# A change to a kernel

A Trainium2 kernel in raw Bass. Each change is traced through the code before it is run; then its result is given, and at the end why.

## The inputs

From the reference program:

~~~python
D_MODEL = 1024
BATCH = 1
SEQ = 1024
DEPTH = 1
CHUNK = 64
N_MIXERS = 3
N_HEADS = 16
HEAD_DIM = D_MODEL // N_HEADS
Q_BLOCK = 128
SG_CHUNK = 128
SG_WIDTH = D_MODEL
SG_GROUPS = 8
SG_GROUP_DIM = SG_WIDTH // SG_GROUPS
CONV_WIDTH = 31
D_FF = 4 * D_MODEL
N_A = (DEPTH + 2) // N_MIXERS
N_B = (DEPTH + 1) // N_MIXERS
N_C = DEPTH // N_MIXERS
EPS = 1e-6
D_MIX = D_MODEL
D_POOL = D_MIX // 4
POOL_WINDOWS = (2, 4, 8, 16)
N_POOL_GROUPS = len(POOL_WINDOWS)
POOL_GROUP = D_POOL // N_POOL_GROUPS
D_RWKV = D_MIX - D_POOL
HEAD_SIZE = 64
N_RWKV_HEADS = D_RWKV // HEAD_SIZE
D_DECAY_LORA = 64
D_AAA_LORA = 64
D_GATE_LORA = 128
D_RWKV_IN = 3 * D_RWKV + D_DECAY_LORA + D_AAA_LORA + D_GATE_LORA
D_IN = D_POOL + D_RWKV_IN
N_GROUPS = 4
EXPERTS_PER_GROUP = 8
N_EXPERTS = N_GROUPS * EXPERTS_PER_GROUP
TOP_K = 2
D_EXPERT = D_MODEL // 4
ROW_BLOCK = 128
LN_EPS = 1e-5
LNX_EPS = 64e-5
DEEPNORM_ALPHA = (2.0 * DEPTH) ** 0.25
DEEPNORM_BETA = (8.0 * DEPTH) ** -0.25
def setup_inputs(seed=0):
    out = dict(first_inputs(seed))
    for name, value in second_inputs(seed + 1).items():
        if name != "x":
            out[name + "_2"] = value
    return out
def setup_inputs(seed=0):
    import zlib
    import numpy as np
    out = dict(_drawn_inputs(seed))
    spreads = {}
    factors = {'norm_mix': 4.219,
     'fox_q_norm': 5.695,
     'fox_k_norm': 6.257,
     'a0_2': 4.622,
     'k_k_2': 23.644,
     'k_a_2': 3.193,
     'lnx_b_2': 28.92,
     'ln1_b_2': 3.768,
     'router_group_b_2': 4.998,
     'router_expert_b_2': 7.635,
     'ln2_b_2': 5.52,
     'w_up_2': 4.148,
     'lnx_g_2': 3.401}
    for name, (base, spread) in spreads.items():
        noise = np.random.default_rng([zlib.crc32(name.encode()), seed]).standard_normal(out[name].shape)
        drawn = base * np.exp(spread * noise) if base else spread * noise
        out[name] = __import__('jax').numpy.asarray(drawn.astype(out[name].dtype))
    for name, factor in factors.items():
        out[name] = (out[name] * factor).astype(out[name].dtype)
    return out
~~~

## The kernel

This version passes the check below. Parts that the changes do not touch are left out, as marked.

~~~python
from contextlib import ExitStack
import concourse.bass as bass
from concourse import mybir
F32 = mybir.dt.float32
BF16 = mybir.dt.bfloat16
I32 = mybir.dt.int32
U32 = mybir.dt.uint32
ALU = mybir.AluOpType
ACT = mybir.ActivationFunctionType
AX = mybir.AxisListType
P = 128
S = 1024
D = 1024
# ... lines 14 to 16 left out
HEADS = 16
# ... lines 18 to 30 left out
    def sb(self, name, shape, dt=F32):
        return self.stack.enter_context(self.nc.sbuf_tensor(f"{self.tag}_{name}", shape, dt))
    def ps(self, name, shape, dt=F32):
        return self.stack.enter_context(self.nc.psum_tensor(f"{self.tag}_{name}", shape, dt))
    def sem(self, name):
        handle = self.stack.enter_context(self.nc.semaphore(f"{self.tag}_{name}"))
        USED.append(handle)
        return handle
# ... lines 39 to 52 left out
def constants(nc, scope):
# ... lines 54 to 58 left out
    with Scope(nc, "cst") as c, nc.Block() as block:
        cleared = c.sem("cleared")
# ... lines 61 to 80 left out
        last = nc.tensor.matmul(pmod[:, m:m + 1], lhsT=acc[m // KT][:, (m % KT) * P:(m % KT + 1) * P],
                                rhs=ones[:, 0:1], start=True, stop=True)
# ... lines 83 to 86 left out
def first_columns_of_modulation(nc, dve, bank, cols, modc, finished):
    shift, scale = turned_rows(bank)
    bias, norm = KT, 7 * KT
# ... lines 90 to 97 left out
def modulation_columns(nc, dve, pmod, cols, n, modc, finished):
    bias, norm = KT + 3 * n * KT, KT + (6 + n) * KT
# ... lines 100 to 106 left out
def stage_norm_qkv(nc, x, cols1, w_ada, w_f, b_f, w_qkv, qk_gain, main, xres, modc, cols, silu, hT, wf, fb, ss, f_rows, gates, norm, gain, ident):
# ... lines 108 to 118 left out
    BLOCKS_OF = {"c11": (0, 0), "c22": (1, 1), "c21": (1, 0), "c12": (0, 1)}
    SQUARES = ("c11", "c22", "c21", "c12")
    with Scope(nc, "qkv") as s:
# ... lines 122 to 124 left out
        ps = s.ps("ps", [P, 8, NB])
# ... lines 126 to 167 left out
        with nc.Block() as block:
# ... lines 169 to 188 left out
            def _(pe):
                def product(c, i, name):
# ... lines 191 to 197 left out
                    t1, t2 = i * P, NB + i * P
# ... lines 199 to 214 left out
                def turn(r):
# ... lines 216 to 280 left out
            def _(act):
                def squares(c, i, name):
# ... lines 283 to 286 left out
                    t2, n2 = BLOCKS_OF[name]
# ... lines 288 to 329 left out
                for k in ON_ACT:
                    nc.scalar.activation(hT[:, k, :], hT[:, k, :], ACT.Identity, scale=modc[:, 0, 0, k:k + 1],
                                         bias=modc[:, 0, 1, k:k + 1]).then_inc(shifted_a, 1)
# ... lines 333 to 349 left out
            def _(dve):
# ... lines 351 to 370 left out
                def block_of(c, i, name):
                    t2, n2 = BLOCKS_OF[name]
# ... lines 373 to 377 left out
                def reduce_squares(c, i, name):
                    t2, n2 = BLOCKS_OF[name]
# ... lines 380 to 522 left out
        self.at = {}
    def add(self, *key):
        self.at[key] = len(self.at)
# ... lines 526 to 549 left out
def stage_attention(nc, x, xres, qkv, norm, gain, tail, f_rows, w_ada, w_o, silu, ada_acc, ident, ident16, future16):
    first = attention_turns()
    with Scope(nc, "att") as s:
# ... lines 553 to 560 left out
        wa = s.sb("wa", [P, 2, D])
        score = s.ps("score", [P, 4, NB])
        turn = s.ps("turn", [P, 2, NB])
# ... lines 564 to 578 left out
        with nc.Block() as block:
# ... lines 580 to 755 left out
            def _(act):
# ... lines 757 to 775 left out
                def exps(g, h):
# ... lines 777 to 779 left out
                    nc.scalar.activation(logits[g % 2][:, h, 0:(i + 1) * P], logits[g % 2][:, h, 0:(i + 1) * P], ACT.Exp,
                                         scale=-1.0, bias=nmax[:, g % 4, h, last:last + 1],
# ... lines 782 to 803 left out
            def _(pool):
                def stage(p):
                    for w in range(2):
                        heads = slice(w * HEADS + 2 * p, w * HEADS + 2 * p + 2)
# ... lines 808 to 825 left out
def finish_pass(nc, dve, C, gate, xres, t1, ended, base, copied):
# ... lines 827 to 832 left out
    def row(c, t, n, from_step):
        cs = slice(n * NB, (n + 1) * NB)
        dve.wait_ge(ended, from_step)
        scaled = step(nc.vector.tensor_tensor(c, c, gate[:, cs], ALU.mult))
# ... lines 837 to 866 left out
def stage_out_mlp(nc, main, tail, early, w1, w2, w_head, xres, ada_acc, b_ada, cols, modc, gates, ones, ident):
# ... lines 868 to 872 left out
    with Scope(nc, "mlp") as s:
# ... lines 874 to 878 left out
        ps = s.ps("ps", [P, 8, NB])
# ... lines 880 to 918 left out
        up, down, taken, part, squared = s.sem("up"), s.sem("down"), s.sem("taken"), s.sem("part"), s.sem("squared")
# ... lines 920 to 974 left out
        with nc.Block() as block:
# ... lines 976 to 1018 left out
            def _(pe):
# ... lines 1020 to 1024 left out
                def out_product(q, name):
# ... lines 1026 to 1028 left out
                    t1, t2 = 2 * q, 2 * q + 1
# ... lines 1030 to 1033 left out
                    rows, cols_of = {"m1": (main[:, t1, 0:NB], WO11), "m2": (main[:, t1, NB:D], WO21), "m5": (OS1, OT1),
# ... lines 1035 to 1102 left out
                def down_product(g, j, name):
                    t1, t2 = ((2 * (g % 2) + e) * P for e in range(2))
# ... lines 1105 to 1108 left out
                    T, S = down_sum[j % 2][0:3], down_sum[j % 2][3]
# ... lines 1110 to 1174 left out
            def _(act):
# ... lines 1176 to 1192 left out
                def take_h(half, c):
                    act.wait_ge(turned, half * KT + c + 1)
                    b = turn_bank(c) if half else 4 + c % 4
                    nc.scalar.activation(hT[:, c, half * NB:(half + 1) * NB], ps[:, b, :], ACT.Identity,
                                         scale=modc[:, 1, 0, c:c + 1], bias=modc[:, 1, 1, c:c + 1]).then_inc(h_taken, 1)
# ... lines 1198 to 1240 left out
            def _(dve):
                def sums_of(n):
                    A11, A12, A21, A22 = (w1s[:, n % 2, k0:k0 + HK, f * P:(f + 1) * P]
                                          for f, k0 in ((0, 0), (0, HK), (1, 0), (1, HK)))
                    S = [sums[n % 2][:, i, :].rearrange("p (k f) -> p k f", k=HK) for i in range(4)]
# ... lines 1246 to 1296 left out
                def down_sums(g, j, i, x):
                    at = FPAIRS * g + j
                    T, S = down_sum[j % 2][0:3], down_sum[j % 2][3]
# ... lines 1300 to 1317 left out
                    else:
                        t1, t2 = ((2 * (g % 2) + e) * P for e in range(2))
# ... lines 1320 to 1450 left out
PAIRS = 6
HS = 64
NPAR = 10
MU_R, MU_K, MU_V, W0, A0, K_K, K_A, R_K, LNX_G, LNX_B = range(NPAR)
WIN = 64
WPAIRS = S // P // 2
LEVELS = 6
# ... lines 1458 to 1461 left out
class Steps:
    def __init__(self, sem, names):
        self.sem, self.names = sem, names.split()
    def at(self, i, name):
        return i * len(self.names) + self.names.index(name) + 1
class Early:
    def __init__(self, scope, par_all):
        self.par_all = par_all
        self.ws = scope.sb("ws", [P, 3, KT, P])
        self.up = scope.sb("up", [P, 3, P])
        self.gains = scope.sb("gains", [P, PAIRS * P])
        self.cst = scope.sb("cst", [P, 4 + LEVELS + 1, WIN])
        self.head_of = scope.sb("head_of", [P, 2])
        self.keep = scope.sb("keep", [P, 2 * P])
def stage_pool(nc, main, tail, early, head_cols, pool_w, inv_count, lora_in, gate, xres, y_dram, ident, pre, A):
# ... lines 1477 to 1479 left out
    with Scope(nc, "pool") as s:
# ... lines 1481 to 1484 left out
        ps = s.ps("ps", [P, 8, NB])
# ... lines 1486 to 1493 left out
        mm, copied, cleared, ended = s.sem("mm"), s.sem("copied"), s.sem("cleared"), s.sem("ended")
# ... lines 1495 to 1498 left out
        with nc.Block() as block:
            @block.sync
            def _(sp):
                sp.dma_start(hc[:], head_cols).then_inc(c_in, 16)
                sp.dma_start(pw[:], pool_w).then_inc(c_in, 16)
                sp.dma_start(ic[:], inv_count).then_inc(c_in, 16)
                sp.dma_start(pre.par_all[:], A["unit_cols"]).then_inc(pre_in, 16)
                sp.dma_start(pre.up[:], A["lora_up"][0]).then_inc(pre_in, 16)
# ... lines 1507 to 1509 left out
                sp.dma_start(pre.head_of[:], A["head_consts"]).then_inc(pre_in, 16)
# ... lines 1511 to 1553 left out
            def _(act):
                def take(half, n):
                    act.wait_ge(mm, place(half, n) + 1)
                    nc.scalar.copy(z[:, n, PAD + half * NB:PAD + (half + 1) * NB], ps[:, place(half, n), :]).then_inc(copied, 1)
                def scale_pooled(half, n):
                    i = 2 * half + POOLED.index(n)
                    act.wait_ge(pooled, i + 1)
                    nc.scalar.activation(mixed[:, n, half * NB:(half + 1) * NB], ps[:, i, :], ACT.Identity,
                                         scale=hc[:, 2 + n:3 + n]).then_inc(scaled, 1)
                for n in GROUP_ORDER:
                    take(0, n)
                for c in range(KT):
                    act.wait_ge(x_turned, c + 1)
                    nc.scalar.copy(xT[:, c, 0:NB], ps[:, 4 + c % 4, :]).then_inc(x_taken, 1)
# ... lines 1568 to 1570 left out
                nc.scalar.activation(lora_in[:, 1, :], lora_in[:, 1, :], ACT.Sigmoid).then_inc(bent, 1)
                act.wait_ge(lora, 4)
                nc.scalar.activation(lora_in[0:HS, 0, :], lora_in[0:HS, 0, :], ACT.Tanh).then_inc(bent, 1)
# ... lines 1574 to 1582 left out
            def _(dve):
# ... lines 1584 to 1618 left out
                nc.vector.memset(z[:, :, 0:PAD], 0.0).then_inc(cleared, 1)
                nc.vector.memset(acc[:, :, 0:PAD], 0.0).then_inc(cleared, 1)
                dve.wait_ge(ended, 15)
                dve.wait_ge(cleared, 2)
# ... lines 1623 to 1630 left out
def stage_rwkv(nc, ps, main, tail, early, pre, w_rkv, lora_up, ln_rows, lora_in, w_mix, ident):
    UT = 2 * P
    UNITS = PAIRS * WPAIRS
    NW = UT // WIN
    HALVES = P // WIN
    MID = WIN // 2 - 1
    TOP = LEVELS - 1
# ... lines 1638 to 1646 stand in the diff
        Z = s.sb("Z", [P, 3, UT + 1])
        rkv = s.sb("rkv", [P, 3, UT])
        R, K, V = (rkv[:, n, :] for n in range(3))
        T0, LW, L, LM, SA, AG, RK, KK, SQ, EP, EN, EX = (
            early[:, n * UT:(n + 1) * UT] for n in range(12))
        ends = s.sb("ends", [P, NW + 1])
# ... lines 1653 to 1659 stand in the diff
        KB = s.sb("KB", [P, 2, 2, P])
        tm = s.sb("tm", [P, 2, 3, P])
        GM = tail[:, 1536:2560].rearrange("p (h w n c) -> p h w n c", h=2, w=2, n=4)
        TI = tail[:, 0:256].rearrange("p (u c) -> p u c", u=4)
        TX = tail[:, 256:512].rearrange("p (u c) -> p u c", u=4)
# ... lines 1665 to 1675 left out
        mv = s.sb("mv", [P, 4, 2])
        rstd = s.sb("rstd", [P, 3, 4])
        def mixed(u):
            n = min(u, UNITS - 1)
            return mixT[:, 2 + n // WPAIRS, n % WPAIRS * UT:(n % WPAIRS + 1) * UT]
# ... lines 1681 to 1697 stand in the diff
        pe_y = Steps(s.sem("pe_norm"), "back")
        act_y = Steps(s.sem("act_norm"), "y_root n0 n1 n2 n3")
        dve_y = Steps(s.sem("dve_norm"), "s0 s1 s2 s3 a0 a1 a2 a3 y_eps y_inv y_nb y_out")
        pool_y = Steps(s.sem("pool_norm"), "y_g y_bv")
        pool_a = Steps(s.sem("pool_make"), "rk")
        def units():
            return [(2 * h + w, w, h) for h in range(2) for w in range(2)]
        def rows(e):
            return slice(e * WIN, (e + 1) * WIN)
        def heads(h):
            return slice(h * HS, (h + 1) * HS)
# ... lines 1709 to 1714 left out
        def wait(eng, steps, unit, name):
            if not (isinstance(unit, int) and unit < 0):
                eng.wait_ge(steps.sem, steps.at(unit, name))
        def each_unit(eng, body, around_last=None):
            for q in range(-1, UNITS + 1):
                last = q % WPAIRS == WPAIRS - 1
                nxt = q + 1 < UNITS
# ... lines 1722 to 1726 left out
        with nc.Block() as block:
            @block.sync
            def _(sp):
                for n in range(2):
                    sp.dma_start(main[:, :, D + n * NB:D + (n + 1) * NB], w_mix[n]).then_inc(mix_in, 16)
                for p in range(1, PAIRS):
                    for n in (1, 0, 2):
                        sp.wait_ge(pe_a.sem, pe_a.at((p - 1) * WPAIRS + WPAIRS - 1, "rkv"[n]))
                        sp.dma_start(ws[:, n, :, :], w_rkv[p][:, n, :, :]).then_inc(w_in[n], 16)
                        if n == 0:
                            sp.wait_ge(pe_a.sem, pe_a.at((p - 1) * WPAIRS + WPAIRS - 1, "g"))
                            sp.dma_start(up[:], lora_up[p]).then_inc(up_in, 16)
                sp.wait_ge(mix_in, 32)
                sp.wait_ge(pe_a.sem, pe_a.at(UNITS - 1, "g"))
                for n in range(2):
                    sp.dma_start(lora_in[:, n, :], ln_rows[n].partition_broadcast(P)).then_inc(rows_in, 16)
                sp.wait_ge(rows_in, 32)
            @block.tensor
            def _(pe):
                A_BANK, B_BANK = 6, 7
                def body(q, col, new_pair, prev, win, nxt):
# ... lines 1748 to 1760 stand in the diff
                        for k in range(KT):
                            last = nc.tensor.matmul(ps[:, B_BANK, 0:UT], lhsT=ws[:, 1, k, :], rhs=columns(k, slice(0, P)),
                                                    start=(k == 0), stop=(k == KT - 1))
                        last.then_inc(pe_a.sem, 1)
                    def project(n, halves):
# ... lines 1766 to 1768 left out
                        if 0 in halves:
# ... lines 1770 to 1772 left out
                                wait(pe, act_a, u, "a")
                            else:
                                wait(pe, act_a, u, "g")
                                if win:
                                    wait(pe, act_w, q, "aw1")
                        for at in halves:
                            k, half = at // 2, at % 2
                            for m in range(2):
                                last = nc.tensor.matmul(ps[heads(m), banks[half], 0:UT], lhsT=ws[heads(half), n, k, heads(m)],
                                                        rhs=columns(k, heads(half)), start=(k == 0), stop=(k == KT - 1))
                        if 2 * KT - 1 in halves:
                            last.then_inc(pe_a.sem, 1)
                    def gram(w):
                        for n in range(2):
                            at = (2 * w + n) * 2 * WIN
                            for i, h, e in quarters(w):
                                last = nc.tensor.matmul(ps[rows(e), 2 + h, at:at + 2 * WIN].rearrange("p (a b) -> p a b", a=2),
                                                        lhsT=KB[heads(h), w, 1 - n, rows(e)],
                                                        rhs=AR[heads(h), u % 2, :, w * P + e * WIN:w * P + (e + 1) * WIN],
                                                        start=True, stop=True)
# ... lines 1793 to 1803 stand in the diff
                                                     V[:, w * P:(w + 1) * P])):
                                last = nc.tensor.transpose(ps[:, w, n * P:(n + 1) * P], src, ident[:])
# ... lines 1806 to 1813 stand in the diff
                        wait(pe, act_w, y, "y1")
                        nc.tensor.matmul(ps[:, B_BANK, UT:2 * UT], lhsT=up[:, 2, :], rhs=lora_in[:, 1, bass.ds(col, UT)],
                                         start=True, stop=True).then_inc(pe_a.sem, 1)
                        project_keys()
                    if win:
                        wait(pe, act_w, q, "b3")
                        wait(pe, dve_w, q, "gk")
                        for i, w, h, e, to in crossed():
# ... lines 1822 to 1838 stand in the diff
                            project(2, range(0, 1))
                        if l == 4:
                            project(2, range(4, 8))
                        if l == 5:
                            if prev:
                                if nxt:
                                    wait(pe, dve_a, u, "n2")
                                elif win:
                                    wait(pe, dve_w, q, "bon")
# ... lines 1848 to 1862 left out
                    for l in range(1, LEVELS):
                        if win:
                            wait(pe, dve_w, q, f"ti{l - 1}")
# ... lines 1866 to 1868 left out
                            last.then_inc(pe_w.sem, 1)
                        between(l)
                        if win:
                            wait(pe, act_w, q, f"x{l}")
                            if l == 1:
                                wait(pe, act_w, q, "tx_1")
                            else:
                                wait(pe, dve_w, q, f"tx{l - 1}")
                            if l == TOP and nxt:
                                wait(pe, dve_a, u, "r_z")
# ... lines 1879 to 1885 left out
                            last.then_inc(pe_w.sem, 1)
                        behind(l)
                    project(2, range(13, 16))
                    if not win:
                        if nxt:
                            wait(pe, dve_a, u, "R")
                            for w in range(2):
                                last = gram(w)
                            last.then_inc(pe_a.sem, 1)
                        return
                    wait(pe, dve_w, q, f"tx{TOP}")
                    wait(pe, act_w, q, "aw1")
                    if prev:
                        wait(pe, dve_y, y, "y_out")
                    elif nxt:
                        wait(pe, dve_a, u, "n2")
                    for tile in range(2):
# ... lines 1903 to 1906 left out
                        last.then_inc(pe_w.sem, 1)
# ... lines 1908 to 1929 left out
                    def e_state(n):
# ... lines 1931 to 1933 left out
                        last.then_inc(pe_w.sem, 1)
                    def y_state(n):
                        for h in range(2):
                            last = nc.tensor.matmul(y_out(h, n // HALVES, n % HALVES), lhsT=QT[heads(h), n, :], rhs=ST[heads(h), n, :],
                                                    start=False, stop=True)
                        return last
                    if nxt:
                        wait(pe, act_a, u, "v")
                    else:
                        wait(pe, act_w, y, "y1")
                    y_from_v(0)
                    wait(pe, act_w, q, "gh0")
                    e_from_v(0)
                    wait(pe, act_w, q, "gh1")
                    for w in range(2):
                        for i, h, e in quarters(w):
# ... lines 1950 to 1956 stand in the diff
                            last = nc.tensor.matmul(ps[heads(h), e, w * HS:(w + 1) * HS], lhsT=GH[rows(e), i, 0, :],
                                                    rhs=tm[rows(e), w, 0, heads(h)], start=True, stop=True)
                    last.then_inc(pe_w.sem, 1)
                    y_from_h(0)
                    e_from_h(0).then_inc(pe_w.sem, 1)
                    wait(pe, act_w, q, "z")
# ... lines 1963 to 1985 stand in the diff
                        gram(1).then_inc(pe_a.sem, 1)
# ... lines 1987 to 1993 stand in the diff
                        wait(pe, act_w, UNITS - 1, "y1")
                        wait(pe, dve_w, UNITS - 1, "st3")
                        wait(pe, dve_y, (PAIRS - 1) * WPAIRS, "y_out")
# ... lines 1997 to 2003 stand in the diff
            def _(act):
                def body(q, col, new_pair, prev, win, nxt):
                    u, y = q + 1, q - 1
                    def make(*args, **kw):
                        if nxt:
                            nc.scalar.activation(*args, **kw).then_inc(act_a.sem, 1)
                    def copy(steps, dst, src):
                        nc.scalar.copy(dst, src).then_inc(steps.sem, 1)
                    def bank(b):
                        return ps[:, b, 0:UT]
                    def x_out(l):
                        if win:
                            wait(act, pe_w, q, f"x{l}")
                            if l == 1:
# ... lines 2018 to 2027 stand in the diff
                        copy(act_w, AW[:, 0:2, 0, :], ps[:, 0:2, 0:HS])
                        for e in range(2):
                            copy(act_w, AW[rows(1 - e), 2:4, 0, :], ps[rows(e), 0:2, HS:P])
                        for w in range(2):
                            for h in range(2):
                                nc.scalar.activation(tm[:, w, 0, heads(h)], ps[:, w, P + h * HS:P + (h + 1) * HS], ACT.Identity,
                                                     scale=n2[:, w, h:h + 1]).then_inc(act_w.sem, 1)
                        wait(act, dve_w, q, "tx0")
                        for e in range(2):
                            copy(act_w, TX[rows(1 - e), 2:4, :], XS[rows(e), 2:4, :])
                    if nxt:
                        wait(act, pe_a, u, "k")
                        copy(act_a, Z[:, 1, 1:], bank(7))
                        copy(act_a, mixed(u), ps[:, 7, UT:2 * UT])
                    if win:
                        wait(act, pe_w, q, "ak_v")
# ... lines 2044 to 2046 left out
                    if nxt:
                        wait(act, dve_a, u, "kk")
# ... lines 2049 to 2059 left out
                    if nxt:
                        wait(act, pe_a, u, "r")
                        copy(act_a, Z[:, 0, 1:], bank(6))
                    if prev:
                        wait(act, dve_y, y, "y_nb")
                        for n in range(4):
                            nc.scalar.activation(YN[:, n // 2, n % 2, :], Y[:, n // 2, n % 2, :], ACT.Identity,
                                                 scale=rstd[:, 1, n:n + 1], bias=rstd[:, 2, n:n + 1]).then_inc(act_y.sem, 1)
                    x_out(4)
                    x_out(5)
                    if nxt:
                        wait(act, pe_a, u, "v")
                        copy(act_a, Z[:, 2, 1:], bank(7))
                    if win:
                        for w in range(2):
                            wait(act, pe_w, q, f"gh{w}")
                            copy(act_w, GH[:].rearrange("p (h w) a d -> p h w (a d)", w=2)[:, :, w, :],
                                 ps[:, 4 - 2 * w:6 - 2 * w, 0:P])
                        wait(act, pe_w, q, "z")
                        copy(act_w, ZT[:].rearrange("p (w e) d -> p w e d", e=HALVES),
                             ps[:, 0:HALVES, 0:2 * HS].rearrange("p e (w d) -> p w e d", w=2))
# ... lines 2081 to 2086 stand in the diff
                def body(q, col, new_pair, prev, win, nxt):
                    u, y = q + 1, q - 1
                    tt = nc.gpsimd.tensor_tensor
                    if prev:
                        gain = gains[:, (y // WPAIRS) * P:(y // WPAIRS + 1) * P].unsqueeze(1).to_broadcast([P, 2, P])
# ... lines 2092 to 2094 left out
                        wait(pool, pool_w, y, "bv")
# ... lines 2096 to 2098 left out
                    if win:
                        wait(pool, dve_w, q, "bon")
                        wait(pool, act_w, q, "b3")
                        tt(BV[:], tm[:, :, 2, :].rearrange("p w (h d) -> p w h d", h=2),
                           bon[:].unsqueeze(3).to_broadcast([P, 2, 2, HS]), ALU.mult).then_inc(pool_w.sem, 1)
                    if nxt:
                        wait(pool, dve_a, u, "r")
                        tt(RK[:], R, K, ALU.mult).then_inc(pool_a.sem, 1)
                each_unit(pool, body)
            @block.vector
            def _(dve):
                tt, ts, stt = nc.vector.tensor_tensor, nc.vector.tensor_scalar, nc.vector.scalar_tensor_tensor
                copy, rec, put = nc.vector.tensor_copy, nc.vector.reciprocal, nc.vector.copy_predicated
                block_of = [m.bitcast(U32).unsqueeze(1).unsqueeze(1).to_broadcast([P, 2, 2, WIN]) for m in level]
                def by_head(a):
                    return a[:].rearrange("p (h w) t -> p h w t", h=2)
                def windows(a):
# ... lines 2116 to 2123 stand in the diff
                        if nxt:
                            if need:
                                wait(dve, dve_a, u, need)
                            ins_of(*args, **kw).then_inc(dve_a.sem, 1)
                    def norm(need, ins_of, *args, **kw):
# ... lines 2129 to 2132 left out
                    def window(need, ins_of, *args, **kw):
                        if win:
                            if need:
                                wait(dve, dve_w, q, need)
                            ins_of(*args, **kw).then_inc(dve_w.sem, 1)
                    def get(steps, unit, name, exists):
                        if exists:
                            wait(dve, steps, unit, name)
                    def t_in(l):
                        if l < TOP:
                            get(pe_w, q, f"t{l}", win)
                            window(None, put, by_head(TI), block_of[l],
                                   ps[:, 2:4, 0:2 * WIN].rearrange("p h (w t) -> p h w t", w=2))
                            window(f"ti{l}", nc.vector.transpose, tail[:, 256:384], tail[:, 0:128])
                            for e in range(2):
                                window(None, nc.vector.transpose, tail[rows(1 - e), 384:512], tail[rows(e), 128:256])
                        else:
# ... lines 2150 to 2159 stand in the diff
                    for w in range(2):
                        for h in range(2):
                            window(None, stt, out=GM[:, h, w, 0:2, :].rearrange("p a b -> p (a b)"),
                                   in0=ps[:, 2 + h, 4 * w * WIN:(4 * w + 2) * WIN],
                                   scalar=n2[:, w, h:h + 1], in1=causal[:, 0:2 * WIN], op0=ALU.mult, op1=ALU.mult)
# ... lines 2165 to 2172 left out
                    window("tx0_0", nc.vector.transpose, tail[:, 0:128], tail[:, 256:384])
                    window("tx0", nc.vector.transpose, tail[:, 128:256], tail[:, 640:768])
                    get(act_w, y, "y1", prev)
                    for n in range(4):
                        norm(None, nc.vector.bn_stats, stats[:, n, :], Y[:, n // 2, n % 2, :])
# ... lines 2178 to 2186 stand in the diff
                    make("scan", tt, windows(LM), windows(L), windows(L)[:, :, MID:MID + 1].to_broadcast([P, NW, WIN]), ALU.subtract)
                    make("lm", tt, EX[:], LM[:], LW[:], ALU.subtract)
                    make("lm", copy, ends[:, 1:NW + 1], windows(LM)[:, :, WIN - 1])
                    make("ends", tt, fac_log[:], ends[:, 0:NW], windows(L)[:, :, MID], ALU.add)
                    make("fac", copy, ends[:, 0:1], ends[:, NW:NW + 1])
                    if new_pair is not None:
                        wait(dve, dve_a, u - 1, "carry")
                        nc.vector.memset(Z[:, :, 0:1], 0.0).then_inc(zeroed, 1)
                        dve.wait_ge(zeroed, new_pair + 1)
                    get(act_a, u, "k", nxt)
                    make(None, tt, T0[:], Z[:, 1, 0:UT], Z[:, 1, 1:], ALU.subtract)
# ... lines 2198 to 2210 stand in the diff
                    norm("y_inv", stt, out=rstd[:, 2, :], in0=mv[:, :, 0], scalar=-1.0, in1=rstd[:, 1, :], op0=ALU.mult, op1=ALU.mult)
                    t_in(3)
# ... lines 2213 to 2220 stand in the diff
                        wait(dve, act_a, y, "g")
                        wait(dve, pe_y, y, "back")
                        norm(None, stt, out=gate_then_out, in0=ps[:, 5, 0:UT], scalar=par_all[:, y * NPAR + LNX_B:y * NPAR + LNX_B + 1],
                             in1=gate_then_out, op0=ALU.add, op1=ALU.mult)
                    t_in(5)
# ... lines 2226 to 2229 left out
                    make("k_a", tt, KB[:, :, 0, :], K.rearrange("p (w t) -> p w t", w=2), tiles(EN), ALU.mult)
# ... lines 2231 to 2255 left out
                    else:
                        window("st2", ts, STF[:], ST[:, NW - 1, :], fac_exp[:, 0:1], None, ALU.mult)
                        get(pe_w, q, "e3", win)
                        window("stf3", stt, out=ST[:, 0, :], in0=ps[:, HALVES - 1, 0:HS], scalar=fac_exp[:, 0:1], in1=STF[:],
                               op0=ALU.mult, op1=ALU.add)
                    get(act_a, u, "fac", nxt)
# ... lines 2262 to 2268 stand in the diff
    for c in range(2):
        done(nc.vector.bn_stats(stats[:, c, :], src[:, c * NB:(c + 1) * NB]))
    done(nc.vector.bn_aggr(mv[:, 0:2], stats[:].rearrange("p a b -> p (a b)")))
    nc.vector.tensor_scalar(mv[:, 2:3], mv[:, 1:2], LN_EPS, None, ALU.add).then_inc(root_ready, 1)
# ... lines 2273 to 2303 left out
def stage_mix_route(nc, ps, mixT, ws, rows, hres, h_dram, w_router, b_router, counts_in, tok_of_row, routing, w_gu, w_d, gu, dn,
# ... lines 2305 to 2309 left out
    with Scope(nc, "mixr") as s:
# ... lines 2311 to 2335 left out
        with nc.Block() as block:
# ... lines 2337 to 2350 left out
            def _(pe):
# ... lines 2352 to 2356 left out
                def turn(t):
# ... lines 2358 to 2437 left out
            def _(dve):
                step = [0]
                tt, ts, stt, red, ttr = (nc.vector.tensor_tensor, nc.vector.tensor_scalar, nc.vector.scalar_tensor_tensor,
# ... lines 2441 to 2478 left out
                def find_slot(t):
# ... lines 2480 to 2493 left out
                    for c in range(2):
                        ts(slot[:, c, t % 2, :], iota_p, pos[:, c, t:t + 1], None, ALU.is_equal).then_inc(slotted_half, 1)
# ... lines 2496 to 2519 left out
def stage_experts_combine(nc, h_dram, w_gu, w_d, gu, dn, xg, over, tok_of_row, routing, y_dram, room, rows, diag, hres, dest, wgt, ln_rows,
                          out_rows, ident):
    NW = 4
    RING = 4
    with Scope(nc, "ex") as s:
# ... lines 2525 to 2540 left out
        ps = s.ps("ps", [P, 2 * RING, NB])
        px, pg, ph, py = (ps[:, 2 * n:2 * n + 2, :] for n in range(4))
# ... lines 2543 to 2564 left out
        with nc.Block() as block:
# ... lines 2566 to 2654 left out
            def _(pe):
# ... lines 2656 to 2660 left out
                def up(ring, b, n):
# ... lines 2662 to 2808 left out
            def _(dve):
# ... lines 2810 to 2841 left out
                tt, ts, red, stt = (nc.vector.tensor_tensor, nc.vector.tensor_scalar, nc.vector.tensor_reduce,
# ... lines 2843 to 2941 left out
def first_program(nc, A, scope, xres, f_rows, consts):
# ... lines 2943 to 2956 left out
    tail = scope.sb("tail", [P, 7 * NB])
# ... lines 2958 to 2968 left out
            ps = x.ps("ps", [P, 8, NB])
# ... lines 2970 to 2988 left out
def layouts_second(np, I):
# ... lines 2990 to 3000 left out
    pool_w = np.zeros((P, 2, P), np.float32)
# ... lines 3002 to 3005 left out
    up = np.zeros((PAIRS, P, 3, P), np.float32)
# ... lines 3007 to 3020 left out
    heads = (a[:, None] // 64 == np.arange(2)[None, :]).astype(np.float32)
# ... lines 3022 to 3055 left out
def kernel(**inputs):
# ... lines 3057 to 3059 left out
    I = {k: np.asarray(v) for k, v in inputs.items()}
    L = {**layouts_first(np, I), **layouts_second(np, I), **layouts_third(np, I)}
    nc = _bacc.Bacc("TRN2", target_bir_lowering=False, num_devices=1)
    arrays, A = {}, {}
    for name, a in L.items():
        a = np.ascontiguousarray(a)
        arrays[f"in_{name}"] = a
        A[name] = nc.dram_tensor(f"in_{name}", a.shape, mybir.dt.from_np(a.dtype), kind="ExternalInput").ap()
    out = nc.dram_tensor("out_0", (1, S, D), F32, kind="ExternalOutput").ap()
    h_rows = nc.dram_tensor("h_rows", (S, D), F32, kind="Internal").ap()
    f_rows = nc.dram_tensor("f_rows", (HEADS, S), F32, kind="Internal").ap()
    y_rows = nc.dram_tensor("y_rows", (ROWS, D), F32, kind="Internal").ap()
    USED.clear()
    with Scope(nc, "all") as g:
        consts = constants(nc, g)
        xres = g.sb("xres", [P, TT, D])
        main, tail, early, gates, norm = first_program(nc, A, g, xres, f_rows, consts)
# ... lines 3077 to 3080 left out
~~~

## The check

Each version is built for the chip and then run in the instruction-level simulator with its race detector on. The run must end, and the outputs must be finite and agree with the reference within bounds. A version can fail by a data race, a semaphore race, a deadlock, NaN or inf, wrong values, a read of memory that it has not written, or a refusal by the build. The simulator fills memory that was never written with NaN and refuses most reads of bytes that still belong to an earlier tile. The race detector takes semaphore waits and drains, with what follows from them, as order. Queue order serves between TensorE's matmuls and transposes, except in the row-tile case below; on another engine it does not order a compute instruction's write after an earlier compute instruction's read, whatever the distance. It also counts as data races, when nothing orders them, two engines on one PSUM bank and 32-partition quadrant, reads included; two matmuls from different row tiles of one tiling mode into one bank and quadrant; and two Pool instructions in which different Q7 cores both read or both write the same 16 partitions, the cores being counted from each operand's start partition. A wait on an engine's compute instruction covers its earlier compute instructions. Most reads of SBUF or PSUM bytes last written under another tensor's name are refused, padding included.

## Change 1, to the kernel above

~~~diff
--- before.py
+++ after.py
@@ -1638,9 +1638,9 @@
     with Scope(nc, "rwkv") as s:
         ws, up, par_all, gains, cst, head_of, keep = pre.ws, pre.up, pre.par_all, pre.gains, pre.cst, pre.head_of, pre.keep
         xT, mixT = main[:, :, 2 * D:3 * D], main[:, :, 0:D]
-        par = s.sb("par", [P, NPAR])
-        half = s.sb("half", [P, 4])
-        one_ka = s.sb("one_ka", [P, 1])
+        halves = tail[:, 768:768 + UNITS * NPAR]
+        rest_ka = tail[:, 1024:1024 + UNITS * NPAR]
+        rk_all = tail[:, 1280:1280 + 2 * UNITS].rearrange("p (u h) -> p u h", h=2)
         causal = cst[:, 0:4, :].rearrange("p a b -> p (a b)")
         level = [cst[:, 4 + n, :] for n in range(LEVELS)]
         same_place = cst[:, 4 + LEVELS, :]
@@ -1653,7 +1653,6 @@
         fac_log = s.sb("fac_log", [P, NW])
         fac_exp = s.sb("fac_exp", [P, NW])
         fac_in = s.sb("fac_in", [P, NW - 1])
-        rk_of = s.sb("rk_of", [P, 2])
         n2 = s.sb("n2", [P, 2, 2])
         bon = s.sb("bon", [P, 2, 2])
         AR = early[:, 12 * UT:16 * UT].rearrange("p (a b c) -> p a b c", a=2, b=2)
@@ -1681,17 +1680,17 @@
         w_in = [s.sem("w_in_r"), s.sem("w_in_k"), s.sem("w_in_v")]
         mixed_first, rows_in = s.sem("mixed_first"), s.sem("rows_in")
         up_in, cleared, zeroed, mix_in = s.sem("up_in"), s.sem("cleared"), s.sem("zeroed"), s.sem("mix_in")
-        pe_l = Steps(s.sem("pe_lora"), "w a")
+        pe_l = Steps(s.sem("pe_lora"), "wa")
         pe_a = Steps(s.sem("pe_make"), "g k kk_sum r v gram")
         act_a = Steps(s.sem("act_make"), "w a k g kk_sq ep en ex fac r v")
-        dve_a = Steps(s.sem("dve_make"), "par half one_ka lw scan lm lx ends fac ends_on k_d k kk ag k_a rk_of sq_max n2 "
+        dve_a = Steps(s.sem("dve_make"), "lw scan lm lx ends fac ends_on k_d k kk ag k_a sq_max n2 "
                       "r_z r_d r sakk A B K v_z v_d v R carry fac_in")
-        pe_w = Steps(s.sem("pe_win"), "bonus turn ak_v " +
-                     " ".join(f"x{l} t{l}" for l in range(1, TOP)) + f" x{TOP} u{TOP} gh0 gh1 q z own0 "
+        pe_w = Steps(s.sem("pe_win"), "turn ak_v x1 t1 x2 bonus t2 " +
+                     " ".join(f"x{l} t{l}" for l in range(3, TOP)) + f" x{TOP} u{TOP} gh0 gh1 q z own0 "
                      "e0 own1 e1 y_half e2 own2 e3 y")
         act_w = Steps(s.sem("act_win"), "tmkv aw0 aw0_0 aw0_1 b0 b1 b2 b3 tx_0 tx_1 aw1 " + " ".join(f"x{l}" for l in range(1, LEVELS)) +
                       " gh0 gh1 z y0 y1")
-        dve_w = Steps(s.sem("dve_win"), "gb0 gb1 gb2 gb3 ab0 ab1 tx0_0 tx0 gk ti0_0 ti0 bon ti1 tx1_0 tx1_1 tx1 ti2 tx2_0 tx2_1 tx2 "
+        dve_w = Steps(s.sem("dve_win"), "gb0 gb1 gb2 gb3 ab0 ab1 tx0_0 tx0 gk ti0_0 ti0 ti1 tx1_0 tx1_1 tx1 ti2 tx2_0 tx2_1 tx2 bon "
                       "ti3 tx3_0 tx3_1 tx3 ti4 tx4_0 tx4_1 tx4 tx5 "
                       "stf0 q st0 stf1 st1 stf2 st2 stf3 st3")
         pool_w = Steps(s.sem("pool_win"), "bv")
@@ -1748,13 +1747,15 @@
                     u, y = q + 1, q - 1
                     def columns(k, part):
                         return xT[part, k, (col + NB) % S:(col + NB) % S + UT]
-                    def decay_and_rate(unit, n):
+                    def decay_and_rate(unit):
                         if unit >= UNITS:
                             return
                         if unit and unit % WPAIRS == 0:
                             pe.wait_ge(up_in, 16 * (unit // WPAIRS))
-                        nc.tensor.matmul(ps[:, 4, n * UT:(n + 1) * UT], lhsT=up[:, n, :],
-                                         rhs=lora_in[:, 0, bass.ds(unit % WPAIRS * UT, UT)], start=True, stop=True).then_inc(pe_l.sem, 1)
+                        for n in range(2):
+                            last = nc.tensor.matmul(ps[:, 4 + n, 0:UT], lhsT=up[heads(n), n, :],
+                                                    rhs=lora_in[heads(n), 0, bass.ds(unit % WPAIRS * UT, UT)], start=True, stop=True)
+                        last.then_inc(pe_l.sem, 1)
                     def project_keys():
                         if new_pair:
                             pe.wait_ge(w_in[1], 16 * new_pair)
@@ -1793,11 +1794,6 @@
                         return last
                     if win:
                         wait(pe, dve_a, q, "R")
-                        wait(pe, pool_a, q, "rk")
-                        for w in range(2):
-                            last = nc.tensor.matmul(ps[:, 5, 2 * w:2 * w + 2], lhsT=RK[:, w * P:(w + 1) * P], rhs=rk_of[:],
-                                                    start=True, stop=True)
-                        last.then_inc(pe_w.sem, 1)
                         wait(pe, dve_w, y, "st3")
                         for w in range(2):
                             for n, src in enumerate((AR[:, q % 2, 0, w * P:(w + 1) * P], KB[:, w, 1, :], KB[:, w, 0, :],
@@ -1806,8 +1802,7 @@
                         last.then_inc(pe_w.sem, 1)
                     if nxt:
                         if u < 2:
-                            for n in range(2):
-                                decay_and_rate(u, n)
+                            decay_and_rate(u)
                         if new_pair:
                             pe.wait_ge(up_in, 16 * new_pair)
                         wait(pe, act_a, u - 1, "v")
@@ -1822,17 +1817,25 @@
                             last = nc.tensor.matmul(ps[rows(to), h, w * HS:(w + 1) * HS], lhsT=GM[rows(e), h, w, 2, :],
                                                     rhs=tm[rows(e), w, 2, heads(h)], start=True, stop=True)
                         last.then_inc(pe_w.sem, 1)
+                    def sums_by_head(at, rows_of, factor):
+                        for w in range(2):
+                            for h in range(2):
+                                for e in range(HALVES):
+                                    last = nc.tensor.matmul(ps[rows(e), 5 * h, at + w:at + w + 1],
+                                                            lhsT=rows_of[heads(h), w * P + e * WIN:w * P + (e + 1) * WIN],
+                                                            rhs=factor[heads(h), h:h + 1], start=True, stop=True)
+                        return last
                     def between(l):
                         if l == 1:
                             project(0, range(0, 4))
                         if l == 2:
+                            if win:
+                                wait(pe, act_w, q, "aw1")
+                                wait(pe, pool_a, q, "rk")
+                                sums_by_head(0, RK, rk_all[:, q, :]).then_inc(pe_w.sem, 1)
                             if nxt:
                                 wait(pe, act_a, u, "kk_sq")
-                                wait(pe, dve_w, q, "bon")
-                                for w in range(2):
-                                    last = nc.tensor.matmul(ps[:, 5, 2 * w:2 * w + 2], lhsT=SQ[:, w * P:(w + 1) * P], rhs=head_of[:],
-                                                            start=True, stop=True)
-                                last.then_inc(pe_a.sem, 1)
+                                sums_by_head(2, SQ, head_of).then_inc(pe_a.sem, 1)
                             project(0, range(7, 10))
                         if l == 3:
                             project(0, range(13, 16))
@@ -1950,7 +1953,9 @@
                             last = nc.tensor.matmul(ps[heads(h), 2 + e, w * WIN:(w + 1) * WIN], lhsT=GH[rows(e), i, 0, :],
                                                     rhs=GM[rows(e), h, w, 1, :], start=True, stop=True)
                     last.then_inc(pe_w.sem, 1)
+                    wait(pe, dve_w, q, "bon")
                     if nxt:
+                        wait(pe, dve_a, u, "n2")
                         wait(pe, dve_a, u, "v_z")
                     for w in range(2):
                         for i, h, e in quarters(w):
@@ -1963,23 +1968,23 @@
                     wait(pe, dve_w, y, "st3")
                     wait(pe, pe_w, q, "own0")
                     e_state(0)
-                    wait(pe, dve_w, q, "q")
-                    y_state(0)
                     e_from_v(1)
                     e_from_h(1).then_inc(pe_w.sem, 1)
                     wait(pe, dve_w, q, "st0")
                     e_state(1)
+                    wait(pe, dve_w, q, "q")
+                    y_state(0)
                     y_state(1).then_inc(pe_w.sem, 1)
-                    decay_and_rate(u + 1, 0)
+                    if nxt:
+                        wait(pe, dve_a, u, "R")
+                        gram(0)
                     wait(pe, dve_w, q, "st1")
                     wait(pe, pe_w, q, "own1")
                     e_state(2)
                     wait(pe, act_w, q, "y0")
                     y_from_v(1)
                     y_from_h(1).then_inc(pe_w.sem, 1)
-                    if nxt:
-                        wait(pe, dve_a, u, "R")
-                        gram(0)
+                    decay_and_rate(u + 1)
                     wait(pe, dve_w, q, "st2")
                     e_state(3)
                     if nxt:
@@ -1987,7 +1992,6 @@
                     wait(pe, pe_w, q, "own2")
                     y_state(2)
                     y_state(3).then_inc(pe_w.sem, 1)
-                    decay_and_rate(u + 1, 1)
                 def mix_first(n):
                     if n == 0:
                         pe.wait_ge(mix_in, 32)
@@ -1997,7 +2001,7 @@
                     for k in range(KT):
                         nc.tensor.matmul(ps[:, n, :], lhsT=mixT[:, k, 0:P], rhs=main[:, k, D + n * NB:D + (n + 1) * NB],
                                          start=(k == 0), stop=(k == KT - 1)).then_inc(mixed_first, 1)
-                pe.wait_ge(cleared, 2)
+                pe.wait_ge(cleared, 5)
                 each_unit(pe, body, mix_first)
                 pe.wait_ge(mixed_first, 2 * KT)
             @block.scalar
@@ -2018,10 +2022,10 @@
                                 wait(act, act_w, q, "tx_1")
                             copy(act_w, XS[:].rearrange("p (h w) t -> p h (w t)", h=2), ps[:, 2:4, 0:2 * WIN])
                     if nxt:
-                        wait(act, dve_a, u, "one_ka")
-                        wait(act, pe_l, u, "a")
-                        make(LW[:], ps[:, 4, 0:UT], ACT.Tanh, bias=half[:, 0:1], scale=0.5)
-                        make(SA[:], ps[:, 4, UT:2 * UT], ACT.Tanh, bias=half[:, 1:2], scale=0.5)
+                        wait(act, dve_a, u - 1, "fac_in")
+                        wait(act, pe_l, u, "wa")
+                        make(LW[:], ps[:, 4, 0:UT], ACT.Tanh, bias=halves[:, u * NPAR + W0:u * NPAR + W0 + 1], scale=0.5)
+                        make(SA[:], ps[:, 5, 0:UT], ACT.Tanh, bias=halves[:, u * NPAR + A0:u * NPAR + A0 + 1], scale=0.5)
                     if win:
                         wait(act, pe_w, q, "turn")
                         copy(act_w, tm[:, :, 1:3, :], ps[:, 0:2, 2 * P:4 * P].rearrange("p w (a b) -> p w a b", a=2))
@@ -2081,6 +2085,7 @@
                         for w in range(2):
                             wait(act, pe_w, q, ("y_half", "y")[w])
                             copy(act_w, Y[:, w, :, :], ps[:, 6:8, 0:HS])
+                act.wait_ge(cleared, 5)
                 each_unit(act, body)
             @block.gpsimd
             def _(pool):
@@ -2116,8 +2121,6 @@
                     return a[:].rearrange("p (n t) -> p n t", n=NW)
                 def tiles(a):
                     return a[:].rearrange("p (w t) -> p w t", w=2)
-                def col_of(n):
-                    return par[:, n:n + 1]
                 def body(q, col, new_pair, prev, win, nxt):
                     u, y = q + 1, q - 1
                     def make(need, ins_of, *args, **kw):
@@ -2150,10 +2153,9 @@
                             get(pe_w, q, f"u{l}", win)
                             window(f"tx{l - 1}", put, by_head(TX), block_of[l],
                                    ps[:, 4, 0:4 * WIN].rearrange("p (h w t) -> p h w t", h=2, w=2))
-                    get(dve_a, u - 1, "fac_in", nxt)
-                    make(None, copy, par[:], par_all[:, u * NPAR:(u + 1) * NPAR] if nxt else None)
-                    make("par", ts, half[:], par[:, W0:K_A + 1], 0.5, None, ALU.mult)
-                    make("par", ts, one_ka[:], col_of(K_A), -0.5, 1.0, ALU.mult, ALU.add)
+                    def col_of(n, table=par_all):
+                        at = min(u, UNITS - 1) * NPAR + n
+                        return table[:, at:at + 1]
                     get(pe_a, q, "gram", win)
                     if win:
                         wait(dve, dve_a, q, "n2")
@@ -2178,9 +2180,6 @@
                     for n in range(4):
                         norm("s3" if n == 0 else None, nc.vector.bn_aggr, mv[:, n, :], stats[:, n, :])
                     norm("a3", ts, rstd[:, 0, :], mv[:, :, 1], LNX_EPS, None, ALU.add)
-                    get(pe_w, q, "bonus", win)
-                    get(pool_w, y, "bv", win and prev)
-                    window(None, copy, bon[:].rearrange("p w h -> p (w h)"), ps[:, 5, 0:4])
                     get(act_a, u, "a", nxt)
                     make(None, ts, LW[:], LW[:], 0.5 * DECAY, 0.5 * DECAY, ALU.mult, ALU.add)
                     make("lw", nc.vector.tensor_tensor_scan, L[:], keep[:], LW[:], 0.0, ALU.mult, ALU.add)
@@ -2198,13 +2197,15 @@
                     make("k_d", stt, out=K, in0=T0[:], scalar=col_of(MU_K), in1=Z[:, 1, 1:], op0=ALU.mult, op1=ALU.add)
                     make("k", ts, KK[:], K, col_of(K_K), None, ALU.mult)
                     t_in(1)
-                    make("one_ka", ts, AG[:], SA[:], half[:, 3:4], one_ka[:], ALU.mult, ALU.add)
+                    make(None, ts, AG[:], SA[:], col_of(K_A, halves), col_of(K_A, rest_ka), ALU.mult, ALU.add)
                     make("ag", tt, K, K, AG[:], ALU.mult)
-                    make("par", ts, rk_of[:], head_of[:], col_of(R_K), None, ALU.mult)
                     t_in(2)
+                    get(pe_w, q, "bonus", win)
+                    get(pool_w, y, "bv", win and prev)
+                    window(None, copy, bon[:].rearrange("p w h -> p h w"), ps[:, 0:6:5, 0:2])
                     get(pe_a, u, "kk_sum", nxt)
                     get(act_w, q, "b3", win and nxt)
-                    make(None, ts, n2[:].rearrange("p w h -> p (w h)"), ps[:, 5, 0:4], 2.0, 2e-24, ALU.mult, ALU.max)
+                    make(None, ts, n2[:].rearrange("p w h -> p h w"), ps[:, 0:6:5, 2:4], 2.0, 2e-24, ALU.mult, ALU.max)
                     make("sq_max", rec, n2[:].rearrange("p w h -> p (w h)"), n2[:].rearrange("p w h -> p (w h)"))
                     get(act_y, y, "y_root", prev)
                     norm(None, rec, rstd[:, 1, :], rstd[:, 1, :])
@@ -2213,8 +2214,8 @@
                     get(act_a, u, "r", nxt)
                     make(None, tt, Z[:, 0, 1:], ps[:, 4, 0:UT], Z[:, 0, 1:], ALU.add)
                     make("r_z", tt, T0[:], Z[:, 0, 0:UT], Z[:, 0, 1:], ALU.subtract)
+                    t_in(4)
                     make("r_d", stt, out=R, in0=T0[:], scalar=col_of(MU_R), in1=Z[:, 0, 1:], op0=ALU.mult, op1=ALU.add)
-                    t_in(4)
                     make("ag", stt, out=SA[:], in0=SA[:], scalar=1.0, in1=KK[:], op0=ALU.add, op1=ALU.mult)
                     if prev:
                         gate_then_out = mixed(y)
@@ -2262,7 +2263,12 @@
                     make(None, copy, fac_in[:], fac_exp[:, 1:NW])
                 nc.vector.memset(ends[:], 0.0).then_inc(cleared, 1)
                 nc.vector.memset(ST[:], 0.0).then_inc(cleared, 1)
-                dve.wait_ge(cleared, 2)
+                ts(halves, par_all[:], 0.5, None, ALU.mult).then_inc(cleared, 1)
+                ts(rest_ka, par_all[:], -0.5, 1.0, ALU.mult, ALU.add).then_inc(cleared, 1)
+                tt(rk_all, head_of[:].unsqueeze(1).to_broadcast([P, UNITS, 2]),
+                   par_all[:].rearrange("p (u n) -> p u n", n=NPAR)[:, :, R_K:R_K + 1].to_broadcast([P, UNITS, 2]),
+                   ALU.mult).then_inc(cleared, 1)
+                dve.wait_ge(cleared, 5)
                 each_unit(dve, body)
                 dve.wait_ge(dve_y.sem, dve_y.at(UNITS - 1, "y_out"))
 def layer_norm_steps(nc, dve, src, stats, mv, g_row, b_row, n, done, root_ready, rooted):
~~~

### Trace

1. Hunks in order:
 - Parameter tables: `halves` at tail 768:1008, `rest_ka` at 1024:1264, `rk_all` at 1280:1328. `par`, `half`, `one_ka`, `rk_of` go.
 - Step lists: `pe_l` has one name, `dve_a` loses four, `bonus` moves between x2 and t2, `bon` after tx2.
 - `decay_and_rate`: K=64 halves of `up`, into banks 4 and 5.
 - `sums_by_head`: bonus and kk_sum in banks 0 and 5, columns 0:2 and 2:4.
 - PE tail: new waits on bon and n2; y_state(0), gram(0) and decay_and_rate move.
 - PE and ACT wait for `cleared` 5.
 - ACT: `fac_in` of u-1 replaces `one_ka`; SA reads bank 5.
 - DVE: table operands, later `bon`, strided reads `ps[:, 0:6:5, ...]`, t_in(4) earlier, three setup instructions.

2. Tables. UNITS=24, NPAR=10, so `halves` and `rest_ka` have 240 columns each. TI and TX end at 512, the transpose touches 640:768, and GM starts at 1536; the printed regions are disjoint, and `tail` has 3584 columns. Lines 1665 to 1675 could place other tensors there and are left out. Old `half[3]` was 0.5*K_A, now `col_of(K_A, halves)`; `rest_ka` gives 1-0.5*K_A; `rk_all` is head_of*R_K. The values match. `col_of` clamps u to 23, so the last bodies build. The setup raises `cleared` from 2 to 5 on DVE, and PE, ACT and DVE each wait for 5 before a read. Pool reads no table.

3. Counts. `dve_a` loses exactly the four removed makes. AG gives ag, the K product k_a, and the n2 pair sq_max and n2. R is still the third of r_z, r_d, r, since t_in(4) increments only `dve_w`. t_in(2) increments ti2, tx2_0, tx2_1, tx2, and bon follows. On PE, x2 comes first, then between(2) increments bonus, then t2. The tail order is still own0, e0, own1, e1, y_half, e2, own2, e3, y. All lists agree. `pe_l` gets one increment per unit: u=0 and 1 at body starts, u=2..23 from bodies 0..21; 24 and above return.

4. Decay and rate. Is K=64 the same sum? Tanh is applied to `lora_in[0:HS, 0, :]`, the decay half, so rows 0:64 are decay and 64:128 the rate. Each product keeps its own rows; this equals the old full product if `up` is zero elsewhere, as `np.zeros` and the old use imply. The outputs have separate banks, so different row tiles do not share one. The increment is on the second matmul, and the Trainium skill's TensorE page says matmuls complete in order.

5. Is bank 5 free when rate(u+1) is written? In body q, gh0 used banks 4 and 5 and PE waited for `gh0` on ACT. The transposed y in bank 5 was read before `y_out`, also waited for. Bank 4's r half was read at r_z, covered by R. For body 0, decay(1) follows R of unit 0, after n2. As far as these accesses go, it is free.

6. Can bonus overwrite the rate before ACT reads it? PE waits `aw1` of q; ACT issues SA of u earlier in the same body, and the wait covers it. The turned tiles and ak_v in bank 0 are also read by ACT up to aw1. With no window (q=-1), kk_sq follows SA. Both cases close.

7. Does the bon read meet kk_sum in the same banks? DVE waits only for bonus by name, while PE goes on to write columns 2:4 of banks 0 and 5. But t_in(2) precedes bon and executes `get(pe_w, q, f"t{l}", win)` with l=2; t2 is issued after kk_sum. That wait covers kk_sum. The suspicion closes for every window body.

8. Row tiles and values. Head h uses rows heads(h) and bank 5*h, so each bank has one row tile. e picks output rows, w the column. Each matmul is its own start=True group, and clearing bits leaves data already written. PSUM gives (h, w) and the destination is viewed as `p h w`; the layouts agree. `0:6:5` picks banks 0 and 5. n2's overwrite still waits for b3, the last ACT use of it.

9. Later writers. The transpose back into bank 5 waits n2 or bon. z writes banks 0 and 1 after the new waits on bon, and n2 when nxt. v's second half lies in a left-out bank; the wait on aw1 before it and on v_z before z suggests bank 0 or 1. Were it 0, it would meet the sums before n2. The deciding lines 1766 to 1768 are left out.

10. RK now lives longer. Pool writes RK(u) after `wait(pool, dve_w, q, "bon")`, and bon followed bonus. The write is ordered after PE's read. PE's wait on rk of q is met in Pool's previous body, so there is no cycle.

11. Removed DVE wait on fac_in. Which writes leaned on it? ACT now waits for fac_in of u-1 before LW and SA, and DVE waits for act `a` before its first make. Between the top and there only windows of q and norms of y run; their printed inputs are n2, PSUM, causal, parts of `tail` and y data. `wait(dve, dve_a, q, "n2")` covers n2. AG's write follows those waits and u's `lw` and `k_d` waits. For u=0 the ACT wait is skipped, but nothing precedes.

12. gram(0) earlier. Banks 2 and 3 last held gh1 (ACT wait) and q (DVE wait `q`, now just before y_state(0)). Both reads are done. gram uses row tile h in bank 2+h. PE now needs R(u) before e2, where before it needed R only before e3. If DVE made R after taking e2, this would be a deadlock. `dve_a` puts R just before carry and fac_in; lines 2231 to 2255, which fix its place against stf2, are left out. No printed line shows a cycle.

13. y_state(0) after e_from(1): y_from_h(0) was issued before e_from_h(0), whose own0 is waited for, so the row-tile change in banks 6 and 7 is ordered. y_state(0) and y_state(1) share row tile h per bank. e_from(1) previously followed e_state(0) with only the q wait and y_state(0) between; by the dve_w order q precedes st0 and so need not cover e0. Dropping that wait therefore removes no visible e0 ordering, though the e banks themselves are in left-out lines.

14. Weighing. No printed line gives a certain fault. The riskiest new access is DVE's bon read of banks 0 and 5 beside PE's kk_sum, closed by `get(pe_w, q, f"t{l}", win)` in t_in(2). What remains possible is a cycle through the earlier wait on R, then a bank 0 conflict with v or an overlap in `tail`. The forecast is a pass.

Verdict before the run: it passes the check (chance of passing: 80 in 100).

### Result

The version failed with a data race.

~~~text
RaceCondition: Single-core race (core 0)
WRITE(rwkv_rkv) without proper synchronization with prior op READ(rwkv_rkv) which is Pool instruction #49, but this WRITE is only synchronized with Pool instructions through #48.
Prior Instruction I-22711 :  PL TensorTensor wait:S[rwkv_dve_make]>=17 out=[dt.float32@all_early_set+1536:[[4096, 128], [1, 256]]] in=[dt.float32@rwkv_rkv_set:[[768, 128], [1, 256]], dt.float32@rwkv_rkv_set+256:[[768, 128], [1, 256]]] op=AluOpType.mult  update:S[rwkv_pool_make]++1
Current Instruction I-23073 : DVE TensorScalarPtr wait:S[rwkv_dve_make]>=35 out=[dt.float32@rwkv_rkv_set+256:[[768, 128], [1, 256]]] in=[dt.float32@all_early_set:[[4096, 128], [1, 256]], dt.float32@all_norm_set+11:[[256, 128], [1, 1]], dt.float32@rwkv_Z_set+258:[[771, 128], [1, 256]]] op0=AluOpType.mult reverse0=False op1=AluOpType.add reverse1=False apply_transpose=False is_tensor_scalar_addr=False is_scalar_tensor_tensor=True is_tensor_tensor_scan=False negate_second_output=False  update:S[rwkv_dve_make]++1
~~~

## Trying a fix

The prior read is Pool's `tt(RK[:], R, K, ALU.mult)` for unit 0: its wait for 17 is `r`, the seventeenth of 27 `dve_a` names. The current DVE write is `out=K` of unit 1, waiting for 35 = 27 + 8, `k_d`. It is synchronized only through Pool #48, so #49 is uncovered. Before the change, `get(pe_w, q, "bonus", win)` stood ahead of this write, and PE issued bonus after waiting for `rk`. Moving that wait below `t_in(2)`, together with moving PE's wait for `rk` to between(2), removed the cover. The repair must order K's overwrite after `rk` of q. A direct `pool_a` wait just before the write keeps bonus late. R's overwrite still follows bonus, and AG's product into K follows the mended write; no other printed place needs it.

~~~diff
--- before.py
+++ after.py
@@ -2195,4 +2195,5 @@
                     get(act_a, u, "k", nxt)
                     make(None, tt, T0[:], Z[:, 1, 0:UT], Z[:, 1, 1:], ALU.subtract)
+                    get(pool_a, q, "rk", win and nxt)
                     make("k_d", stt, out=K, in0=T0[:], scalar=col_of(MU_K), in1=Z[:, 1, 1:], op0=ALU.mult, op1=ALU.add)
                     make("k", ts, KK[:], K, col_of(K_K), None, ALU.mult)
~~~

The wait covers Pool's read of the old K before DVE overwrites it. Pool issues that `rk` in its previous body, after `bon` of y, so it needs nothing from DVE's current body and brings no cycle. No semaphore count or space changes. A second fault may still hide: the left-out bank of v against the sums in bank 0, the earlier PE wait on R, or a tensor in the left-out lines overlapping the new tables in `tail`. Chance of passing: 85 in 100.

The patched version failed with a data race.

~~~text
RaceCondition: Single-core race (core 0)
WRITE(rwkv_tm) without proper synchronization with prior op READ(rwkv_tm) which is Pool instruction #50, but this WRITE is only synchronized with Pool instructions through #49.
Prior Instruction I-22714 :  PL TensorTensor wait:S[rwkv_act_win]>=8 out=[dt.float32@rwkv_BV_set:[[256, 128], [1, 256]]] in=[dt.float32@rwkv_tm_set+256:[[768, 128], [384, 2], [1, 128]], dt.float32@rwkv_bon_set:[[4, 128], [1, 4], [0, 64]]] op=AluOpType.mult  update:S[rwkv_pool_win]++1
Current Instruction I-21366 : ACT TensorCopy wait:S[rwkv_pe_win]>=27 out=[dt.float32@rwkv_tm_set+128:[[768, 128], [384, 2], [1, 256]]] in=[dt.float32@mixing_ps_set+256:[[4096, 128], [512, 2], [1, 256]]]  update:S[rwkv_act_win]++1
~~~

### A second try, on top of the first

The first fault is gone: Pool #49 is now covered, and a fault that it hid shows. Pool #50 is BV of unit 0, reading `tm[:, :, 2, :]`. The current write is ACT's copy into `tm[:, :, 1:3, :]` for unit 1: `pe_w` has 26 names, so its wait for 27 is `turn` of unit 1. Before the change PE waited for `rk` of q ahead of turn, and Pool issues that `rk` after BV of y. Moving the wait to between(2) left turn without it. ACT needs the missing order before its copy; waiting for `bv` of y there leaves PE's bonus late. It also covers ACT's later writes to `tm` and YN against earlier Pool reads. DVE's `bon` write already waits for `bv`, and its R write follows bonus.

~~~diff
--- before.py
+++ after.py
@@ -2029,4 +2029,5 @@
                     if win:
                         wait(act, pe_w, q, "turn")
+                        wait(act, pool_w, y, "bv")
                         copy(act_w, tm[:, :, 1:3, :], ps[:, 0:2, 2 * P:4 * P].rearrange("p w (a b) -> p w a b", a=2))
                         copy(act_w, AW[:, 0:2, 0, :], ps[:, 0:2, 0:HS])
~~~

ACT now copies into `tm` only after Pool has read the old values. BV of y needs `bon` and `b3` of y, both issued a body earlier, and the old wait for `rk` of q was stricter, so no cycle should arise. For q = 0, `wait` skips the negative unit. No count changes. Left-out lines may still hide a bank conflict of v with the sums in bank 0, an overlap in `tail`, or another write that leaned on the early wait. Chance of passing: 80 in 100.

The patched version passed the check.

The run confirms both waits together, though not on a chip: with K ordered by `rk` and `tm` by `bv`, no third fault showed. Both cure by true order, and bonus stays late. ACT's copy can no longer overlap BV of y. PE before turn would serve as well. The first try's "no other printed place needs it" was false: `tm` did. The second's remark on YN guesses at left-out Pool lines.

## Why change 1 failed

An overwrite on one engine needs an order after another engine's earlier read. The message shows the check asking for it, and the Trainium skill's architecture page backs it: engines run in parallel and synchronise only through semaphores. A late Pool read on a chip could therefore take the next unit's K. How likely that is in time is not run.

The same rule decides `tm`. Before the change one chain guarded both buffers: PE's wait for `rk` of q came ahead of bonus and turn, and DVE and ACT met bonus or turn before their writes.

The trace in hindsight. Step 10 went wrong. It says "RK now lives longer" and closes on "bon followed bonus", which orders Pool's write of RK after PE's read. It never took Pool's inputs R and K and asked who overwrites them next. Step 1 noted the later `bon`, and step 11 followed the removed `fac_in` wait, but no step listed what the moved `get(pe_w, q, "bonus", win)` had covered.

The moved bonus block had a second victim, which no step visited: ACT's `copy(act_w, tm[:, :, 1:3, :], ...)`. The first try's run showed that race.

Step 9's question about v's second half stayed open in the trace. The patched version leaves the sums in banks 0 and 5 and adds no wait there, and it passed, so the check found no conflict. The same holds for the cycle and the `tail` overlap that step 14 left possible. Step 14 was wrong in its forecast of a pass: it ranked DVE's `bon` read as riskiest and did not list the write of K, although the printed lines show that write losing its cover.

To carry over. When a wait or a signalling instruction is moved later, list every access between its old and new place, on every engine that follows it, and check each buffer that the awaited chain's engines read or write, inputs included. Here PE's wait for Pool, passed on through bonus and turn, had guarded both DVE's write of K and ACT's write of `tm`.
